# Semaphores for the saved pool products, and the adaLN reduction slots on the tensor engine, in the layer-0 input projection

A Trainium2 kernel in raw Bass, reviewed for correctness before it was run.

## The reference

~~~python
import math
import jax, jax.numpy as jnp
from jax import lax
import numpy as np
D_MODEL = 1024
BATCH = 1
SEQ = 1024
DEPTH = 2
SSM_HEADS = 16
SSM_HEAD_DIM = 64
SSM_INNER = SSM_HEADS * SSM_HEAD_DIM
SSM_GROUPS = 2
SSM_STATE = 128
SSM_CONV = 5
SSM_CHUNK = 128
SSM_XBC = SSM_INNER + 2 * SSM_GROUPS * SSM_STATE
POOL_WIDTH = D_MODEL
POOL_WINDOWS = (2, 4, 8, 16)
POOL_GROUP = POOL_WIDTH // len(POOL_WINDOWS)
EVEN_IN = SSM_INNER + SSM_XBC + 2 * SSM_HEADS + POOL_WIDTH
EVEN_MIX = SSM_INNER + POOL_WIDTH
ATT_HEADS = 8
ATT_HEAD_DIM = 64
ATT_BLOCK = 128
REL_BUCKETS = 32
REL_MAX_DIST = 128
FF = 2816
FF_CONV = 3
EPS = 1e-6
N_EVEN = (DEPTH + 1) // 2
N_ODD = DEPTH // 2
kernel_name = 'hybrid_ssd_pool_diffattn_encoder'
def rmsnorm(x, g):
    xf = x.astype(jnp.float32)
    y = xf * lax.rsqrt(jnp.mean(xf * xf, axis=-1, keepdims=True) + EPS)
    return (y * g.astype(jnp.float32)).astype(x.dtype)
def dwconv(x, w, b):
    width = w.shape[0]
    y = lax.conv_general_dilated(
        x, w[:, None, :].astype(x.dtype), window_strides=(1,),
        padding=[(width // 2, width // 2)],
        dimension_numbers=('NWC', 'WIO', 'NWC'),
        feature_group_count=x.shape[-1])
    return y + b.astype(x.dtype)
def segsum_exp(a):
    cs = jnp.cumsum(a, axis=-1)
    diff = cs[..., :, None] - cs[..., None, :]
    t = a.shape[-1]
    mask = jnp.tril(jnp.ones((t, t), dtype=bool))
    return jnp.exp(jnp.where(mask, diff, -jnp.inf))
def ssd_scan(x, dt, A, Bm, Cm):
    b, l, h, p = x.shape
    g, n = Bm.shape[-2:]
    r = h // g
    L = SSM_CHUNK
    c = l // L
    xd = (x * dt[..., None]).reshape(b, c, L, g, r, p)
    Bc = Bm.reshape(b, c, L, g, n)
    Cc = Cm.reshape(b, c, L, g, n)
    a = (dt * A).reshape(b, c, L, g, r).transpose(0, 3, 4, 1, 2)
    a_cs = jnp.cumsum(a, axis=-1)
    Lmat = segsum_exp(a)
    y_diag = jnp.einsum('bclgn,bcsgn,bgrcls,bcsgrp->bclgrp', Cc, Bc, Lmat, xd)
    decay_states = jnp.exp(a_cs[..., -1:] - a_cs)
    states = jnp.einsum('bclgn,bgrcl,bclgrp->bcgrpn', Bc, decay_states, xd)
    states = jnp.concatenate([jnp.zeros_like(states[:, :1]), states], axis=1)
    decay_chunk = segsum_exp(jnp.pad(a_cs[..., -1], ((0, 0), (0, 0), (0, 0), (1, 0))))
    states = jnp.einsum('bgrzc,bcgrpn->bzgrpn', decay_chunk, states)[:, :-1]
    y_off = jnp.einsum('bclgn,bcgrpn,bgrcl->bclgrp', Cc, states, jnp.exp(a_cs))
    return (y_diag + y_off).reshape(b, l, h, p)
def multiscale_pool(u):
    bsz, s, _ = u.shape
    cs = jnp.pad(jnp.cumsum(u.astype(jnp.float32), axis=1), ((0, 0), (1, 0), (0, 0)))
    pos = jnp.arange(s)
    outs = []
    for gi, w in enumerate(POOL_WINDOWS):
        lo = jnp.clip(pos - w // 2, 0, s)
        hi = jnp.clip(pos - w // 2 + w, 0, s)
        seg = cs[:, :, gi * POOL_GROUP:(gi + 1) * POOL_GROUP]
        cnt = (hi - lo).astype(jnp.float32)
        outs.append((seg[:, hi] - seg[:, lo]) / cnt[None, :, None])
    mean = jnp.concatenate(outs, axis=-1)
    return (mean - u.astype(jnp.float32)).astype(u.dtype)
def even_mixer(h, w_in, conv_w, conv_b, dt_bias, a_log, d_skip, ssm_norm, pool_w, pool_scale, w_out):
    bsz, s, _ = h.shape
    proj = h @ w_in
    z, xbc, dt_raw, u = jnp.split(
        proj, [SSM_INNER, SSM_INNER + SSM_XBC, SSM_INNER + SSM_XBC + 2 * SSM_HEADS], axis=-1)
    xbc = jax.nn.silu(dwconv(xbc, conv_w, conv_b))
    xs, Bm, Cm = jnp.split(xbc, [SSM_INNER, SSM_INNER + SSM_GROUPS * SSM_STATE], axis=-1)
    xs = xs.astype(jnp.float32).reshape(bsz, s, SSM_HEADS, SSM_HEAD_DIM)
    Bm = Bm.astype(jnp.float32).reshape(bsz, s, SSM_GROUPS, SSM_STATE)
    Cm = Cm.astype(jnp.float32).reshape(bsz, s, SSM_GROUPS, SSM_STATE)
    dt = jax.nn.softplus(dt_raw.astype(jnp.float32) + dt_bias.astype(jnp.float32).reshape(-1))
    dt_f, dt_b = dt[..., :SSM_HEADS], dt[..., SSM_HEADS:]
    A = -jnp.exp(a_log.astype(jnp.float32))
    flip = lambda t: jnp.flip(t, axis=1)
    y_f = ssd_scan(xs, dt_f, A[0], Bm, Cm)
    y_b = flip(ssd_scan(flip(xs), flip(dt_b), A[1], flip(Bm), flip(Cm)))
    y = y_f + y_b + xs * d_skip.astype(jnp.float32)[:, None]
    y = y.reshape(bsz, s, SSM_INNER)
    y = rmsnorm(y * jax.nn.silu(z.astype(jnp.float32)), ssm_norm).astype(h.dtype)
    pg = multiscale_pool(u).reshape(bsz, s, len(POOL_WINDOWS), POOL_GROUP)
    yp = jnp.einsum('bsgc,gcd->bsgd', pg, pool_w).reshape(bsz, s, POOL_WIDTH) * pool_scale
    return jnp.concatenate([y, yp.astype(h.dtype)], axis=-1) @ w_out
def t5_bucket(rel):
    half = REL_BUCKETS // 2
    max_exact = half // 2
    ret = (rel > 0).astype(jnp.int32) * half
    n = jnp.abs(rel)
    nf = jnp.maximum(n, 1).astype(jnp.float32)
    large = max_exact + (jnp.log(nf / max_exact) / math.log(REL_MAX_DIST / max_exact)
                         * (half - max_exact)).astype(jnp.int32)
    large = jnp.minimum(large, half - 1)
    return ret + jnp.where(n < max_exact, n, large)
def odd_mixer(h, w_qkv, lam_q1, lam_k1, lam_q2, lam_k2, subln, w_o, rel_table, layer_idx):
    bsz, s, _ = h.shape
    H, dh = ATT_HEADS, ATT_HEAD_DIM
    q, k, v = jnp.split(h @ w_qkv, 3, axis=-1)
    q = q.reshape(bsz, s, H, 2, dh)
    k = k.reshape(bsz, s, H, 2, dh)
    v = v.reshape(bsz, s, H, 2 * dh)
    lam_init = 0.8 - 0.6 * math.exp(-0.3 * layer_idx)
    f32 = jnp.float32
    lam = (jnp.exp(jnp.sum(lam_q1.astype(f32) * lam_k1.astype(f32)))
           - jnp.exp(jnp.sum(lam_q2.astype(f32) * lam_k2.astype(f32))) + lam_init)
    nblk = s // ATT_BLOCK
    qb = jnp.moveaxis(q.reshape(bsz, nblk, ATT_BLOCK, H, 2, dh), 1, 0)
    kpos = jnp.arange(s)
    scale = dh ** -0.5
    def block(args):
        qi, i = args
        qpos = i * ATT_BLOCK + jnp.arange(ATT_BLOCK)
        bias = rel_table[t5_bucket(kpos[None, :] - qpos[:, None])]
        bias = bias.transpose(2, 0, 1).astype(f32)
        sc = jnp.einsum('bqhmd,bkhmd->bhmqk', qi, k).astype(f32) * scale + bias[None, :, None]
        p = jax.nn.softmax(sc, axis=-1)
        a = p[:, :, 0] - lam * p[:, :, 1]
        return jnp.einsum('bhqk,bkhe->bqhe', a.astype(v.dtype), v)
    o = lax.map(block, (qb, jnp.arange(nblk)))
    o = jnp.moveaxis(o, 0, 1).reshape(bsz, s, H, 2 * dh)
    o = rmsnorm(o, subln) * (1.0 - lam_init)
    return o.reshape(bsz, s, H * 2 * dh) @ w_o
def conv_glu(h, w_up, conv_w, conv_b, w_down):
    gate, val = jnp.split(h @ w_up, 2, axis=-1)
    gate = dwconv(gate, conv_w, conv_b)
    return (jax.nn.silu(gate) * val) @ w_down
def setup_inputs(seed: int = 0) -> dict:
    key = jax.random.key(seed)
    ks = iter(jax.random.split(key, 40))
    nrm = lambda shape, sc: jax.random.normal(next(ks), shape, jnp.float32) * sc
    D = D_MODEL
    x = nrm((BATCH, SEQ, D), 1.0)
    c = nrm((BATCH, D), 1.0)
    norm_g = 1.0 + nrm((DEPTH, 4, D), 0.05)
    w_ada = nrm((DEPTH, D, 6 * D), 0.5 * D ** -0.5)
    b_ada = nrm((DEPTH, 6 * D), 0.02)
    e_w_in = nrm((N_EVEN, D, EVEN_IN), D ** -0.5)
    e_conv_w = nrm((N_EVEN, SSM_CONV, SSM_XBC), SSM_CONV ** -0.5)
    e_conv_b = nrm((N_EVEN, SSM_XBC), 0.02)
    dt0 = jnp.exp(jax.random.uniform(next(ks), (N_EVEN, 2, SSM_HEADS), jnp.float32,
                                     math.log(1e-3), math.log(1e-1)))
    e_dt_bias = dt0 + jnp.log(-jnp.expm1(-dt0))
    e_a_log = jnp.log(jax.random.uniform(next(ks), (N_EVEN, 2, SSM_HEADS), jnp.float32, 1.0, 16.0))
    e_d_skip = 1.0 + nrm((N_EVEN, SSM_HEADS), 0.1)
    e_ssm_norm = 1.0 + nrm((N_EVEN, SSM_INNER), 0.05)
    e_pool_w = nrm((N_EVEN, len(POOL_WINDOWS), POOL_GROUP, POOL_GROUP), POOL_GROUP ** -0.5)
    e_pool_scale = 1.0 + nrm((N_EVEN, POOL_WIDTH), 0.1)
    e_w_out = nrm((N_EVEN, EVEN_MIX, D), EVEN_MIX ** -0.5)
    o_w_qkv = nrm((N_ODD, D, 3 * D), D ** -0.5)
    o_lam_q1 = nrm((N_ODD, ATT_HEAD_DIM), 0.1)
    o_lam_k1 = nrm((N_ODD, ATT_HEAD_DIM), 0.1)
    o_lam_q2 = nrm((N_ODD, ATT_HEAD_DIM), 0.1)
    o_lam_k2 = nrm((N_ODD, ATT_HEAD_DIM), 0.1)
    o_subln = 1.0 + nrm((N_ODD, 2 * ATT_HEAD_DIM), 0.05)
    o_w_o = nrm((N_ODD, D, D), D ** -0.5)
    rel_table = nrm((REL_BUCKETS, ATT_HEADS), 0.5)
    f_w_up = nrm((DEPTH, D, 2 * FF), D ** -0.5)
    f_conv_w = nrm((DEPTH, FF_CONV, FF), FF_CONV ** -0.5)
    f_conv_b = nrm((DEPTH, FF), 0.02)
    f_w_down = nrm((DEPTH, FF, D), FF ** -0.5)
    return {'x': x, 'c': c, 'norm_g': norm_g, 'w_ada': w_ada, 'b_ada': b_ada,
            'e_w_in': e_w_in, 'e_conv_w': e_conv_w, 'e_conv_b': e_conv_b,
            'e_dt_bias': e_dt_bias, 'e_a_log': e_a_log, 'e_d_skip': e_d_skip,
            'e_ssm_norm': e_ssm_norm, 'e_pool_w': e_pool_w, 'e_pool_scale': e_pool_scale,
            'e_w_out': e_w_out, 'o_w_qkv': o_w_qkv, 'o_lam_q1': o_lam_q1, 'o_lam_k1': o_lam_k1,
            'o_lam_q2': o_lam_q2, 'o_lam_k2': o_lam_k2, 'o_subln': o_subln, 'o_w_o': o_w_o,
            'rel_table': rel_table, 'f_w_up': f_w_up, 'f_conv_w': f_conv_w,
            'f_conv_b': f_conv_b, 'f_w_down': f_w_down}
def reference(x, c, norm_g, w_ada, b_ada, e_w_in, e_conv_w, e_conv_b, e_dt_bias, e_a_log,
              e_d_skip, e_ssm_norm, e_pool_w, e_pool_scale, e_w_out, o_w_qkv, o_lam_q1,
              o_lam_k1, o_lam_q2, o_lam_k2, o_subln, o_w_o, rel_table, f_w_up, f_conv_w,
              f_conv_b, f_w_down):
    cs = jax.nn.silu(c)
    for i in range(DEPTH):
        mod = (cs @ w_ada[i] + b_ada[i])[:, None, :]
        shift1, scale1, gate1, shift2, scale2, gate2 = jnp.split(mod, 6, axis=-1)
        hm = rmsnorm(x, norm_g[i, 0]) * (1.0 + scale1) + shift1
        if i % 2 == 0:
            e = i // 2
            out = even_mixer(hm, e_w_in[e], e_conv_w[e], e_conv_b[e], e_dt_bias[e], e_a_log[e],
                             e_d_skip[e], e_ssm_norm[e], e_pool_w[e], e_pool_scale[e], e_w_out[e])
        else:
            o = i // 2
            out = odd_mixer(hm, o_w_qkv[o], o_lam_q1[o], o_lam_k1[o], o_lam_q2[o], o_lam_k2[o],
                            o_subln[o], o_w_o[o], rel_table, i)
        x = x + gate1 * rmsnorm(out, norm_g[i, 1])
        hf = rmsnorm(x, norm_g[i, 2]) * (1.0 + scale2) + shift2
        x = x + gate2 * rmsnorm(conv_glu(hf, f_w_up[i], f_conv_w[i], f_conv_b[i], f_w_down[i]),
                                norm_g[i, 3])
    return x
_drawn_inputs = setup_inputs
def setup_inputs(seed=0):
    import zlib
    import numpy as np
    out = dict(_drawn_inputs(seed))
    spreads = {}
    factors = {'e_conv_b': 7.799,
     'e_d_skip': 6.274,
     'e_ssm_norm': 4.872,
     'o_lam_q2': 3.059,
     'o_subln': 3.936,
     'f_conv_b': 7.906}
    for name, (base, spread) in spreads.items():
        noise = np.random.default_rng([zlib.crc32(name.encode()), seed]).standard_normal(out[name].shape)
        drawn = base * np.exp(spread * noise) if base else spread * noise
        out[name] = __import__('jax').numpy.asarray(drawn.astype(out[name].dtype))
    for name, factor in factors.items():
        out[name] = (out[name] * factor).astype(out[name].dtype)
    return out
~~~

## The kernel before

This version failed with a semaphore race:

~~~text
SemaphoreRace: Activation (I-10435) waits for semaphore $158 yp_saved0 >= 48, which can be met by Pool (I-16437) (incremented it to 48) and also by Pool (I-16444) (incremented it to 64): on hardware the wait may pass after either.
~~~

Parts that the change does not touch are left out, as marked.

~~~python
from contextlib import ExitStack
import numpy as np
import concourse.bass as bass
from concourse import mybir
P = 128
SEQ = 1024
D = 1024
KT = D // P
CH = SEQ // P
HALF = 512
SSM_HEADS, SSM_HEAD_DIM, SSM_GROUPS, SSM_STATE = 16, 64, 2, 128
HPG = SSM_HEADS // SSM_GROUPS
SSM_XBC = 1024 + 2 * SSM_GROUPS * SSM_STATE
POOL_WINDOWS = (2, 4, 8, 16)
ATT_HEADS, ATT_DH = 8, 64
FF = 2816
EPS = 1e-6
LAM_INIT = 0.8 - 0.6 * float(np.exp(-0.3))
MASKED = -float(2 ** 100)
STRIP = 2048 - P
F32 = mybir.dt.float32
F32R = mybir.dt.float32r
ALU = mybir.AluOpType
ACT = mybir.ActivationFunctionType
ds = bass.ds
P_BADA, P_C, P_SSMN, P_PSC, P_SUBLN = 0, 96, 104, 112, 120
P_NG, P_CW = 0, 64
P_FCW, P_FCB, P_CB = 0, 66, 110
U_DT, U_U, U_XS, U_Z = 0, 1, 9, 21
U_OUTB, U_OUTA = 29, 37
U_FFN0, U_ATT, U_WO, U_FFN1 = 45, 111, 135, 143
U_END = 209
ADA_START, ADA_XS, ADA_Z, ADA_END = 8, 24, 34, 48
ADA_PE, ADA_POOL, ADA_DVE = (0, 1, 4), (2, 6), (3, 5, 7)
ADA_IN_XS = (1, 1, 1, 1, 1, 0, 1, 1, 1, 1, 1, 0)
def build(nc, io, out):
    ctx = ExitStack()
    with ctx:
        base = (nc.sbuf_base + 31) // 32 * 32
        KB = 1024
        def at(name, kb, shape, dt=F32):
            return nc.alloc_sbuf_tensor_at(name, shape, dt, offset=base + int(kb * KB))
        def sem(name):
            return ctx.enter_context(nc.semaphore(name))
        X = at("x_res", 0, [P, KT, SEQ])
# ... lines 46 to 50 left out
        AR = 120
        sq_sum = at("square_sum", AR + 36.25, [P, SEQ])
        sq = at("squares", AR + 40.5, [P, 2, SEQ])
        O = at("mix_out", AR + 49, [P, KT, SEQ])
# ... lines 55 to 62 left out
        CPW = 1028
        cp = at("conv_in", AR + 64, [P, 2, CPW])
        ca = at("conv_acc", AR + 72.25, [P, 2, SEQ])
        UPW = 1040
        up = at("pool_in", AR, [P, 2, UPW])
        ta = at("pool_a", AR + 8.25, [P, 2, UPW])
        tb = at("pool_b", AR + 16.5, [P, 2, UPW])
        pg = at("pool_g", AR + 25, [P, 2, SEQ])
        pool_w = at("pool_w", AR + 33, [P, 8, 256])
        edge = at("pool_edge", AR + 41, [P, 4, 16])
        dt_row = at("dt_rows", AR + 42, [P, SEQ])
        MS = AR + 82
# ... lines 75 to 87 left out
        NR = ADA_END - ADA_START
        pick = at("pick_row", MS + 5.25, [P, 2 * NR - 1])
        pG = ctx.enter_context(nc.psum_tensor("psum_gemm", [P, 2, 1024], F32))
        pM = ctx.enter_context(nc.psum_tensor("psum_misc", [P, 2, 1024], F32))
        def scratch(name, shape):
            return nc.dram_tensor(name, shape, F32, kind="Internal").ap()
        z_dram = scratch("z_scratch", [KT, P, SEQ])
        yp_dram = scratch("yp_scratch", [KT, P, SEQ])
        acc_dram = scratch("acc_scratch", [KT, P, SEQ])
        o_dram = scratch("o_scratch", [ATT_HEADS, P, SEQ])
# ... lines 98 to 126 left out
        s_ypm, s_ype = sem("yp_product"), sem("yp_evacuated")
        s_yps = [sem("yp_saved0"), sem("yp_saved1")]
        s_dts = sem("dt_saved")
        s_cch, s_conv, s_silu = sem("conv_step"), sem("conv_done"), sem("silu_done")
        s_zs = [sem("z_saved0"), sem("z_saved1")]
# ... lines 132 to 149 left out
        def gemm_tile(pe, u0, ps, nk=KT, cw=P, m=0, rh=None, rl=None, k_wait=None, ks=None):
            s = u0 % 2
            for k in ks or range(nk):
                if k_wait:
                    k_wait(k)
# ... lines 155 to 169 left out
        KIND = "xOOXOXOXO"
        add_p = [sum({"x": 0, "O": 0, "X": 1}[c] for c in KIND[:e]) for e in range(10)]
        add_v = [sum({"x": KT - 1, "O": KT - 1, "X": 4}[c] for c in KIND[:e]) for e in range(10)]
        splits = [sum(KIND[f] in "xX" or f == 1 for f in range(e)) for e in range(10)]
        LO_POOL = 5
        def o_squares_act(act, e, ready):
# ... lines 176 to 217 left out
        RES_POOL = (0, 3, 6)
# ... lines 219 to 258 left out
        def norm(who, eng, e, src, a, b, between=None):
            between = between or (lambda eng: None)
            n = splits[e]
            def lo(k, done):
# ... lines 263 to 374 left out
        def in_cols(u):
            if u < U_U:
                return 1024 + SSM_XBC + 32 - P
            if u < U_XS:
                return 1024 + SSM_XBC + 32 + pool_tile(u - U_U) * P
            if u < U_Z:
                return 1024 + (u - U_XS) * P
            return (u - U_Z) * P
        def ada_of(u):
            if u < U_U:
                return []
            if u < U_XS:
                return [ADA_START + 2 * (u - U_U), ADA_START + 2 * (u - U_U) + 1]
            if u < U_Z:
                b = ADA_XS + sum(ADA_IN_XS[:u - U_XS])
                return list(range(b, b + ADA_IN_XS[u - U_XS]))
            return [ADA_Z + 2 * (u - U_Z), ADA_Z + 2 * (u - U_Z) + 1] if u < U_OUTB - 1 else []
        block = ctx.enter_context(nc.Block())
        def sp_program(sp):
# ... lines 394 to 431 left out
            for u in range(0, U_OUTB):
                if u + 3 < U_OUTB:
                    load_unit(sp, u + 3, 0, unit_src(w_in, 0, 8, in_cols(u + 3), P))
                elif u + 3 < U_OUTB + 2:
                    load_unit(sp, u + 3, 0, unit_src(w_out, 8, 8, (u + 3 - U_OUTB) * P, P))
                for b in ada_of(u + 1) if u + 1 < U_OUTB else ():
                    ada_load(sp, b)
            stream_rest(sp)
# ... lines 440 to 460 left out
                load_unit(sp, U_WO + j, 0, unit_src(io["o_w_o"][0], 0, 8, j * P, P))
            ffn_stream(sp, 1, U_FFN1)
        def ffn_stream(sp, layer, u0):
            wu, wd = io["f_w_up"][layer], io["f_w_down"][layer]
            with sp.Fori(0, 5) as i:
                for j in range(12):
                    u = u0 + j
                    s = u % 2
                    sp.wait_ge(s_lo, u - 1 + 12 * i)
                    if j < 8:
                        src = unit_src(wu, 0, 8, (j % 2) * FF + (j // 2) * P + i * 512, P)
                    else:
                        src = unit_src(wd, i * 4, 4, (j - 8) * 256, 256)
                    sp.dma_start(w_raw[:, s, :].rearrange("p (k c) -> p k c", k=src.shape[1]), src
                                 ).then_inc(s_loaded[s], 16)
            for j in range(4):
                load_unit(sp, u0 + 60 + j, 0, unit_src(wu, 0, 8, (j % 2) * FF + (20 + j // 2) * P, P))
            for j in range(2):
                load_unit(sp, u0 + 64 + j, 0, unit_src(wd, 20, 2, j * 512, 512))
        def setup_pool(pool):
            pool.memset(ident[:], 0.0).then_inc(s_ident, 1)
            pool.memset(ones[:], 1.0).then_inc(s_ident, 1)
            pool.memset(eps[:], EPS).then_inc(s_ident, 1)
            for n, first in enumerate((s_gev, s_vev, s_dev[0], s_dev[1])):
                pool.memset(credit[:, n:n + 1], 0.0).then_inc(first, 1)
            pool.memset(pick[:], 0.0).then_inc(s_ident, 1)
            pool.wait_ge(s_ident, 4)
            pool.memset(pick[:, NR - 1:NR], 1.0).then_inc(s_ident, 1)
            pool.affine_select(out=ident[:], in_=ident[:], compare_op=ALU.not_equal, fill=1.0, base=0,
                               pattern=[[-1, P]], channel_multiplier=1).then_inc(s_ident, 1)
            pool.wait_ge(s_fc, 4)
            pool.dma_start(f_dram, frow[:]).then_inc(s_fs, 16)
            pool.wait_ge(s_cs, 1)
            for b in ADA_POOL:
                ada_pool(pool, b)
            pool.wait_ge(s_small, 1)
        PR = (121, 124, 122, 66)
        def setup_pe(pe):
            pe.wait_ge(s_ident, 6)
            pe.wait_ge(s_par, 16 * 11)
            for t in range(4):
                last = pe.transpose(pM[:, 0, t * P:t * P + PR[t]], rows[0:PR[t], t, :], ident[0:PR[t], 0:PR[t]])
            last.then_inc(s_parT, 1)
            pe.wait_ge(s_lam, 1)
            pe.matmul(pG[:, 0, 0:2], ones[0:64, :], lamv[0:64, 4:6], start=True, stop=True).then_inc(s_f, 1)
            pe.wait_ge(s_lexp, 1)
            pe.wait_ge(s_atl, 96)
            for n in range(4):
                pe.matmul(pG[0:8, n // 2, (n % 2) * HALF:(n % 2) * HALF + HALF], relt[:], onehot[:, n * HALF:(n + 1) * HALF],
                          start=True, stop=True).then_inc(s_f, 1)
            for j in range(KT):
                if j % 4 == 0:
                    pe.wait_ge(s_xin[j // 4], 16)
                if j < 2:
                    pe.wait_ge(s_fc, 2 * j + 2)
                else:
                    pe.wait_ge(s_xC, j - 1)
                for c in range(CH):
                    last = pe.transpose(pG[:, j % 2, c * P:(c + 1) * P], xin[:, c, j * P:(j + 1) * P], ident[:])
                last.then_inc(s_xT, 1)
            pe.wait_ge(s_cs, 1)
            for b in (0, 1):
                ada_direct_pe(pe, b)
            pe.wait_ge(s_addV, KT - 1)
            sums_pe(pe, O[:, 0])
        def setup_act(act):
            act.wait_ge(s_parC, 4)
            act.activation(cs_c[:], par[:, 0, P_C:P_C + 8], ACT.Silu).then_inc(s_cs, 1)
            act.wait_ge(s_f, 1)
            act.activation(nlam[:, 1:3], pG[:, 0, 0:2], ACT.Exp).then_inc(s_lexp, 1)
            x_squares_act(act, lambda k: act.wait_ge(s_xC, k + 1))
        def setup_dve(dve):
            dve.wait_ge(s_parT, 1)
            for t in range(4):
                dve.tensor_copy(par[:, t, 0:PR[t]], pM[:, 0, t * P:t * P + PR[t]]).then_inc(s_parC, 1)
            dve.wait_ge(s_atl, 96)
            lv = lamv[0:64, 0:4].rearrange("p (a b) -> p a b", b=2)
            dve.tensor_tensor(lamv[0:64, 4:6], lv[:, :, 0], lv[:, :, 1], ALU.mult).then_inc(s_lam, 1)
            dve.wait_ge(s_lexp, 1)
            dve.scalar_tensor_tensor(nlam[:, 0:1], nlam[:, 2:3], -LAM_INIT, nlam[:, 1:2], ALU.add, ALU.subtract
                                     ).then_inc(s_lam, 1)
            dve.wait_ge(s_parC, 4)
            dve.tensor_scalar(nlam[:, 4:5], par[:, 0, P_SUBLN:P_SUBLN + 1], 1.0 - LAM_INIT, None, ALU.mult
                              ).then_inc(s_lam, 1)
            for n in range(4):
                dve.wait_ge(s_f, n + 2)
                dve.tensor_scalar(frow[:, n * HALF:(n + 1) * HALF], pG[0:8, n // 2, (n % 2) * HALF:(n % 2) * HALF + HALF],
                                  -1.0, None, ALU.mult).then_inc(s_fc, 1)
            for j in range(KT):
                dve.wait_ge(s_xT, j + 1)
                dve.tensor_copy(X[:, j], pG[:, j % 2]).then_inc(s_xC, 1)
            for k in range(1, KT):
                if k >= 2:
                    dve.wait_ge(s_addV, k - 1)
                add_squares(dve, 0, 0, k, s_addV)
            ada_dve(dve, ADA_DVE[0])
        def ada_direct_pe(pe, b):
            w = ada_src(pe, b)
            for m in range(2):
                for k in range(KT):
                    last = pe.matmul(pM[:, 1, 512 + 2 * b + m:513 + 2 * b + m], w[:, k, m * P:(m + 1) * P], cs_c[:, k:k + 1],
                                     start=(k == 0), stop=(k == KT - 1), skip_group_check=True)
            last.then_inc(s_red, 1)
        def ada_first_pe(pe):
            for b in range(2, ADA_START):
                if b in ADA_PE:
                    ada_direct_pe(pe, b)
                else:
                    ada_pe(pe, b)
        def first_split_act(act):
            split_hi(act, 0)
            split_hi(act, 1)
        def first_mods_dve(dve):
            ada_dve(dve, ADA_DVE[1])
            for u in range(2):
                split_lo(dve, u)
            ada_dve(dve, ADA_DVE[2])
            dve.wait_ge(s_red, ADA_START)
            dve.wait_ge(s_parC, 4)
            dve.tensor_tensor(mods[:, 0:16], pM[:, 1, 512:528], par[:, 0, 0:16], ALU.add).then_inc(s_mods, 1)
            dve.wait_ge(s_mods, 1)
            scale_coef(dve, 0, 0)
            dve.wait_ge(s_small, 1)
        def scale_coef(dve, layer, half):
            m = mods[:, layer * 48 + half * 24 + 8:layer * 48 + half * 24 + 16]
            g = par[:, 1, P_NG + layer * 32 + half * 16:P_NG + layer * 32 + half * 16 + 8]
            dve.scalar_tensor_tensor(coef[:, layer * 4 + half * 2], m, 1.0, g, ALU.add, ALU.mult).then_inc(s_small, 1)
        def gate_coef(dve, layer, half):
            m = mods[:, layer * 48 + half * 24 + 16:layer * 48 + half * 24 + 24]
            g = par[:, 1, P_NG + layer * 32 + half * 16 + 8:P_NG + layer * 32 + half * 16 + 16]
            dve.tensor_tensor(coef[:, layer * 4 + half * 2 + 1], m, g, ALU.mult).then_inc(s_small, 1)
        def ev_in_wait(pe, q, i=0):
            if q >= 2:
                pe.wait_ge(s_evin[q % 2], q // 2 + i)
        def inproj_pe(pe):
            def unit(u, hook=None):
                pe.wait_ge(s_lo, u + 1)
                ev_in_wait(pe, u)
                gemm_tile(pe, u, pG[:, u % 2], rh=Hh, rl=Hl, k_wait=hook).then_inc(s_used, 1)
            def pool_product(n):
                pe.wait_ge(s_pg, 2 * (n + 1))
                g = 3 - n
                for m in range(2):
                    for n in range(2):
                        q = 4 * (3 - g) + 2 * m + n
                        if q >= 3:
                            pe.wait_ge(s_ype, q - 2)
                        for k in range(2):
                            last = pe.matmul(pM[:, (q % 3) // 2, (q % 3) % 2 * HALF:(q % 3) % 2 * HALF + HALF],
                                             pool_w[:, 2 * g + k, m * P:(m + 1) * P],
                                             pg[:, k, n * HALF:(n + 1) * HALF], start=(k == 0), stop=(k == 1))
                        last.then_inc(s_ypm, 1)
            def hook_of(u):
                def hook(k):
                    if k == 4:
                        for b in ada_of(u - 2)[U_XS <= u - 2 < U_Z and 0 or 1:]:
                            ada_pe(pe, b)
                    if k == 5 and u == U_XS:
                        pool_product(3)
                    if k == 7 and not U_XS <= u - 1 < U_Z:
                        for b in ada_of(u - 1)[:1]:
                            ada_pe(pe, b)
                return hook
            pe.wait_ge(s_fc, 4)
            unit(0, hook=normed(pe, 0))
            for u in range(1, U_XS):
                unit(u, hook=hook_of(u))
                if u == 3:
                    pe.wait_ge(s_pconst, 32)
                if u >= 3 and u % 2 == 1:
                    pool_product((u - 3) // 2)
            for u in range(U_XS, U_OUTB):
                unit(u, hook=hook_of(u))
            for b in ada_of(U_OUTB - 2)[1:]:
                ada_pe(pe, b)
        def inproj_act(act):
            act.wait_ge(s_used, 1)
            act.activation(dt_row[96:128, :], pG[96:128, 0, :], ACT.Copy).then_inc(s_evin[0], 1)
            split_hi(act, 2)
            def yp_evac(q):
                g, m, n = 3 - q // 4, (q // 2) % 2, q % 2
                act.wait_ge(s_ypm, q + 1)
                t = (ca, tb)[q >= 12]
                if 4 <= q < 12 and n == 0:
                    act.wait_ge(s_yps[m], 16 * (q // 4))
                act.activation(t[:, m, n * HALF:(n + 1) * HALF],
                               pM[:, (q % 3) // 2, (q % 3) % 2 * HALF:(q % 3) % 2 * HALF + HALF], ACT.Copy,
                               scale=par[:, 0, P_PSC + 2 * g + m:P_PSC + 2 * g + m + 1]).then_inc(s_ype, 1)
            act.wait_ge(s_init, 4)
            for j in range(8):
                u = U_U + j
                act.wait_ge(s_used, u + 1)
                split_hi(act, u + 2)
                if j >= 2:
                    act.wait_ge(s_pg, j - 1)
                act.activation(up[:, j % 2, 8:8 + SEQ], pG[:, u % 2], ACT.Copy).then_inc(s_evin[u % 2], 1)
                if u >= 3 and u % 2 == 1:
                    for q in range(4):
                        yp_evac(4 * ((u - 3) // 2) + q)
            for q in range(4):
                yp_evac(12 + q)
            def silu(j):
                act.wait_ge(s_conv, j + 1)
                if j == 4:
                    act.wait_ge(s_yps[0], 64)
                    act.wait_ge(s_yps[1], 64)
                act.activation(xbc[:, j], ca[:, j % 2], ACT.Silu).then_inc(s_silu, 1)
            for j in range(12):
                u, s = U_XS + j, j % 2
                act.wait_ge(s_used, u + 1)
                split_hi(act, u + 2)
                act.activation(cp[:, s, 2:2 + SEQ], pG[:, u % 2], ACT.Copy).then_inc(s_evin[u % 2], 1)
                act.wait_ge(s_evin[u % 2], u // 2 + 1)
                if j >= 2:
                    act.wait_ge(s_silu, j - 1)
                else:
                    act.wait_ge(s_yps[s], 48)
                act.activation(ca[:, s], cp[:, s, 0:SEQ], ACT.Identity, bias=par[:, 2, P_CB + j:P_CB + j + 1],
                               scale=par[:, 1, P_CW + j:P_CW + j + 1]).then_inc(s_tap, 1)
                if j:
                    silu(j - 1)
            for j in range(8):
                u = U_Z + j
                s = j % 2
                act.wait_ge(s_used, u + 1)
                split_hi(act, u + 2)
                if j == 0:
                    silu(11)
                if j >= 2:
                    act.wait_ge(s_zs[s], 16 * (j // 2))
                act.activation(cp[:, s, 0:SEQ], pG[:, u % 2], ACT.Silu).then_inc(s_evin[u % 2], 1)
        def inproj_dve(dve):
            for s in range(2):
                dve.memset(up[:, s, 0:8], 0.0).then_inc(s_init, 1)
                dve.memset(up[:, s, 8 + SEQ:UPW], 0.0).then_inc(s_init, 1)
                dve.memset(cp[:, s, 0:2], 0.0).then_inc(s_init, 1)
                dve.memset(cp[:, s, 2 + SEQ:CPW], 0.0).then_inc(s_init, 1)
            dve.wait_ge(s_init, 8)
            split_lo(dve, 2)
            dve.wait_ge(s_pconst, 32)
            e = 0
            adds = 0
            for j in range(8):
                u, s, g = U_U + j, j % 2, 3 - j // 2
                adds += g + 1
                w = (ta, tb)[g % 2]
                split_lo(dve, u + 2)
                for b in ada_of(u)[:1 if j >= 4 else 2]:
                    ada_dve(dve, b)
                dve.wait_ge(s_win, adds)
                dve.tensor_tensor(w[:, s, 8:16], w[:, s, 8:16], edge[:, g, 0:8], ALU.mult).then_inc(s_edge, 1)
                dve.tensor_tensor(w[:, s, SEQ:SEQ + 8], w[:, s, SEQ:SEQ + 8], edge[:, g, 8:16], ALU.mult
                                  ).then_inc(s_edge, 1)
                e += 2
                dve.wait_ge(s_edge, e)
                if j >= 2:
                    dve.wait_ge(s_ypm, 4 * (j // 2))
                dve.scalar_tensor_tensor(pg[:, s], w[:, s, 8:8 + SEQ], 1.0 / POOL_WINDOWS[g],
                                         up[:, s, 8:8 + SEQ], ALU.mult, ALU.subtract).then_inc(s_pg, 1)
                for b in ada_of(u)[1 if j >= 4 else 2:]:
                    ada_dve(dve, b)
            for j in range(12):
                u, s = U_XS + j, j % 2
                split_lo(dve, u + 2)
                dve.wait_ge(s_tap, j + 1)
                for k in range(1, 5):
                    if k > 1:
                        dve.wait_ge(s_cch, 3 * j + k - 1)
                    dve.scalar_tensor_tensor(ca[:, s], cp[:, s, k:k + SEQ], par[:, 1, P_CW + k * 12 + j:P_CW + k * 12 + j + 1],
                                             ca[:, s], ALU.mult, ALU.add).then_inc(s_cch if k < 4 else s_conv, 1)
                for b in ada_of(u):
                    ada_dve(dve, b)
            for j in range(8):
                split_lo(dve, U_Z + j + 2)
                for b in ada_of(U_Z + j):
                    ada_dve(dve, b)
            dve.wait_ge(s_red, ADA_END)
            dve.tensor_copy(ada_r[1][0:NR, :], pM[0:NR, 1, 512:768]).then_inc(s_mods, 1)
        def inproj_pool(pool):
            pool.wait_ge(s_init, 8)
            pool.wait_ge(s_evin[0], 1)
            pool.dma_start(dt_dram, dt_row[96:128, :]).then_inc(s_dts, 16)
            adds = 0
            for j in range(8):
                u, s, g = U_U + j, j % 2, 3 - j // 2
                pool.wait_ge(s_evin[u % 2], u // 2 + 1)
                if j >= 2:
                    pool.wait_ge(s_pg, j - 1)
                for lv, (src, dst, off, lo, hi) in enumerate(((up, ta, None, 1, 1040), (ta, tb, 1, 2, 1039),
                                                              (tb, ta, 2, 4, 1037), (ta, tb, 4, 8, 1032))[:g + 1]):
                    l, r = (lo - 1, lo) if off is None else (lo - off, lo + off)
                    n = hi - lo
                    if lv:
                        pool.wait_ge(s_win, adds)
                    pool.tensor_tensor(dst[:, s, lo:hi], src[:, s, l:l + n], src[:, s, r:r + n], ALU.add
                                       ).then_inc(s_win, 1)
                    adds += 1
                if u >= 3 and u % 2 == 1:
                    yp_save(pool, (u - 3) // 2)
            yp_save(pool, 3)
            for j in range(8):
                u = U_Z + j
                pool.wait_ge(s_evin[u % 2], u // 2 + 1)
                pool.dma_start(z_dram[j], cp[:, j % 2, 0:SEQ]).then_inc(s_zs[j % 2], 16)
            for s in range(2):
                pool.wait_ge(s_zs[s], 64)
                pool.wait_ge(s_yps[s], 64)
            pool.wait_ge(s_dts, 16)
        def yp_save(pool, n):
            for m in range(2):
                pool.wait_ge(s_ype, 4 * n + 2 * m + 2)
                pool.dma_start(yp_dram[2 * (3 - n) + m], (ca, tb)[n == 3][:, m, 0:SEQ]).then_inc(s_yps[m], 16)
        s_ypl = [sem("o_loaded_first"), sem("o_loaded_rest")]
        LOAD_A = 3
        def load_tiles(pool, dst, dram, n=KT):
            for part, (k0, k1) in enumerate(((0, LOAD_A), (LOAD_A, n))):
                pool.dma_start(dst[:, k0:k1], dram[k0:k1].rearrange("k p s -> p k s")).then_inc(s_ypl[part], 16)
        s_oh, s_ol = sem("split_hi_done"), sem("split_lo_done")
        s_evb, s_accs = sem("outb_evacuated"), [sem("acc_saved0"), sem("acc_saved1")]
        def split_O_act(act, n):
            for k in range(KT):
                if k in (0, LOAD_A):
                    act.wait_ge(s_ypl[k > 0], 16 * (n + 1))
                act.activation(Hh[:, k], O[:, k], ACT.Copy).then_inc(s_oh, 1)
        def split_O_dve(dve, n):
            for k in range(KT):
                dve.wait_ge(s_oh, KT * n + k + 1)
                dve.tensor_tensor(Hl[:, k], O[:, k], Hh[:, k].bitcast(F32), ALU.subtract).then_inc(s_ol, 1)
        def gemm8_pe(pe, u0, ev, k_wait=None):
            def body(i, s):
                pe.wait_ge(s_lo, u0 + s + 1 + 2 * i)
                gemm_tile(pe, u0 + s, pG[:, s], rh=Hh, rl=Hl, k_wait=k_wait if i is first else None
                          ).then_inc(s_used, 1)
            first = 0
            body(first, 0)
            body(first, 1)
            with pe.Fori(1, 4) as i:
                for s in range(2):
                    pe.wait_ge(ev, s - 1 + 2 * i)
                    body(i, s)
        def outb_pe(pe):
            gemm8_pe(pe, U_OUTB, s_evb, lambda k: pe.wait_ge(s_ol, k + 1))
            pe.wait_ge(s_mods, 2)
            for m in range(2):
                mm = pe.transpose(pM[:, 0, m * NR:(m + 1) * NR], ada_r[1][0:NR, m * P:(m + 1) * P], ident[0:NR, 0:NR])
            mm.then_inc(s_red, 1)
        def outb_act(act):
            split_O_act(act, 0)
            act.wait_ge(s_ol, KT)
            for j in range(8):
                act.wait_ge(s_used, U_OUTB + j + 1)
                if j >= 2:
                    act.wait_ge(s_accs[j % 2], 16 * (j // 2))
                act.activation(O[:, j % 2], pG[:, j % 2], ACT.Copy).then_inc(s_evb, 1)
                split_hi(act, U_OUTB + j + 2)
        def outb_dve(dve):
            split_O_dve(dve, 0)
            for j in range(8):
                split_lo(dve, U_OUTB + j + 2)
            dve.wait_ge(s_red, ADA_END + 1)
            for m in range(2):
                dve.tensor_tensor(mods[:, 16:96].rearrange("p (r m) -> p r m", m=2)[:, :, m], pM[:, 0, m * NR:(m + 1) * NR],
                                  par[:, 0, 16:96].rearrange("p (r m) -> p r m", m=2)[:, :, m], ALU.add).then_inc(s_mods, 1)
            dve.wait_ge(s_mods, 4)
            for l in range(2):
                for h in range(2):
                    if (l, h) != (0, 0):
                        scale_coef(dve, l, h)
                    gate_coef(dve, l, h)
        def outb_pool(pool):
            load_tiles(pool, O, yp_dram)
            for j in range(8):
                pool.wait_ge(s_evb, j + 1)
                pool.dma_start(acc_dram[j], O[:, j % 2]).then_inc(s_accs[j % 2], 16)
            for s in range(2):
                pool.wait_ge(s_accs[s], 64)
        xS = at("x_S", 32, [P, CH, 1024])
        yS = at("y_S", 64, [P, CH, 1024])
        BS = at("B_S", AR + 48, [P, CH, 256])
        Gm = at("G_scores", AR + 56, [P, 2, SEQ])
        tri = at("tri", AR + 64, [P, 2, P])
        mask = at("mask", AR + 65, [P, 2, P])
        maskR = at("mask_r", AR + 66, [P, 2, P], F32R)
        identR = at("ident_r", AR + 67, [P, P], F32R)
        T2 = at("cs_rows", AR + 68, [64, SEQ], F32R)
        csb = at("exp_bias", AR + 72, [P, CH, 32])
        dtT = at("dt_T", AR + 73, [32, SEQ])
        sel = at("sel", AR + 77, [64, 32])
        selR = at("sel_r", AR + 77.25, [64, 32], F32R)
        dskip = at("d_skip", AR + 77.5, [P, 16])
        dtb = at("dt_bias", AR + 77.625, [P, 32])
        alog = at("a_log", AR + 77.75, [P, 32])
        dtS = at("dt_S", AR + 78, [P, CH, 32])
        offE = at("off_decay", AR + 79, [P, CH, 32])
        wS = at("state_weight", AR + 80, [P, CH, 32])
        dec = at("chunk_decay", AR + 81, [P, CH, 32])
        sp_ = at("softplus", 64, [P, 8, 256])
        aS = at("a_S", 72, [P, CH, 32])
        csS = at("cs_S", 73, [P, CH, 32])
        totS = at("tot_S", 74, [P, CH, 32])
        arg = at("exp_args", 75, [P, 2, CH, 32])
        w0 = at("w0", 77, [P, CH, 32])
        E_ = at("decays", AR, [P, 2, 2, SEQ])
        W_ = at("chunk_weights", AR + 16, [P, 4, SEQ])
        xw = at("x_w", AR, [P, 2, 1024])
        tmp = at("off_tmp", AR + 8, [P, 2, 1024])
        st = at("state", AR + 16, [P, 2, 1024])
        s_sdl, s_sc = sem("ssd_loaded"), sem("ssd_consts")
        s_xst, s_xsc = [sem("xs_T0"), sem("xs_T1")], [sem("xs_copied0"), sem("xs_copied1")]
        s_bt, s_bc = sem("B_transposed"), sem("B_copied")
        s_sp, s_spe, s_cs2, s_csc = (sem("softplus_steps"), sem("softplus_exp"),
                                                  sem("cumsum_done"), sem("cumsum_copied"))
        s_ex, s_T2h, s_T2l = (sem("decays_exp"), sem("cs_rows_hi"),
                                           sem("cs_rows_lo"))
        s_dif, s_exp, s_M, s_xd, s_y, s_yev = ([sem("diff0"), sem("diff1")], sem("exp_done"), sem("weights_done"),
                                               sem("forward_dt"), sem("y_done"), sem("y_evacuated"))
        s_sum = sem("directions_added")
        s_xw, s_Sp, s_st, s_off, s_tmp, s_yacc = ([sem("xw0"), sem("xw1")], [sem("S0"), sem("S1")],
                                                  [sem("st0"), sem("st1")], [sem("off0"), sem("off1")],
                                                  [sem("offtmp0"), sem("offtmp1")], sem("y_accumulated"))
        s_std2 = [sem("st_decayed0"), sem("st_decayed1")]
        s_yt, s_yz = sem("y_transposed"), sem("y_gated")
        s_acl = sem("acc_loaded")
        s_eva = sem("outa_evacuated")
        NC_CONST = 14
        def ssd1_pool(pool):
            pool.dma_start(dtT[:], dt_dram).then_inc(s_sdl, 16)
            pool.dma_start(dskip[:], io["e_d_skip"].to_broadcast([P, 16])).then_inc(s_sdl, 16)
            pool.dma_start(dtb[:], io["e_dt_bias"].rearrange("a b c -> a (b c)").to_broadcast([P, 32])).then_inc(s_sdl, 16)
            pool.dma_start(alog[:], io["e_a_log"].rearrange("a b c -> a (b c)").to_broadcast([P, 32])).then_inc(s_sdl, 16)
            pool.memset(tri[:], 1.0).then_inc(s_sc, 1)
            pool.memset(mask[:], 0.0).then_inc(s_sc, 1)
            pool.memset(sel[:], 0.0).then_inc(s_sc, 1)
            pool.wait_ge(s_sc, 3)
            for d in range(2):
                pool.affine_select(out=tri[:, d], in_=tri[:, d], compare_op=ALU.is_ge, fill=0.0, base=-d,
                                   pattern=[[1, P]], channel_multiplier=-1).then_inc(s_sc, 1)
            for d, sg in ((0, 1), (1, -1)):
                pool.affine_select(out=mask[:, d], in_=mask[:, d], compare_op=ALU.is_ge, fill=MASKED, base=0,
                                   pattern=[[sg, P]], channel_multiplier=-sg).then_inc(s_sc, 1)
            n = 7
            for half in range(2):
                for d in range(2):
                    pool.wait_ge(s_sc, n)
                    pool.affine_select(out=sel[:, 16 * d:16 * d + 16], in_=sel[:, 16 * d:16 * d + 16],
                                       compare_op=ALU.not_equal, fill=1.0 - 2.0 * d, base=-16 * d - 32 * half,
                                       pattern=[[-1, 16]], channel_multiplier=1).then_inc(s_sc, 1)
                    n += 1
            pool.wait_ge(s_sc, n)
            pool.tensor_copy(maskR[:], mask[:]).then_inc(s_sc, 1)
            pool.tensor_copy(identR[:], ident[:]).then_inc(s_sc, 1)
            pool.tensor_copy(selR[:], sel[:]).then_inc(s_sc, 1)
            assert n + 3 == NC_CONST
            pool.wait_ge(s_sdl, 64)
        def ssd1_pe(pe):
            for c in range(CH):
                s = c % 2
                if c >= 2:
                    pe.wait_ge(s_xsc[s], c // 2)
                for j in range(KT):
                    last = pe.transpose(pG[:, s, j * P:(j + 1) * P], xbc[:, j, c * P:(c + 1) * P], ident[:])
                last.then_inc(s_xst[s], 1)
                if c == 3:
                    pe.wait_ge(s_sdl, 64)
                    for cc in range(CH):
                        last = pe.transpose(pM[:, 0, cc * 32:(cc + 1) * 32], dtT[:, cc * P:(cc + 1) * P],
                                            ident[0:32, 0:32])
# ... lines 928 to 1342 left out
        NB = ATT_HEADS * CH
        QM = 18
        O_STD, O_STEP = 2, 4
# ... lines 1346 to 1364 left out
        def att_pe(pe):
# ... lines 1366 to 1376 left out
            def piece(lo, hi):
                while lo < hi:
# ... lines 1379 to 1381 left out
                    if i0 == 0:
                        if n == 0:
                            pe.wait_ge(s_lo, U_ATT + 3 * h + j + 1)
                        if n == 1 and j < 2 or n == 0 and j:
                            pe.wait_ge(s_kql, 4 * h + 2 * j + n)
                        elif n == 1:
# ... lines 1388 to 1667 left out
        LAST = ATT_HEADS - 1
# ... lines 1669 to 1783 left out
_INS = ['x', 'c', 'norm_g', 'w_ada', 'b_ada', 'e_w_in', 'e_conv_w', 'e_conv_b', 'e_dt_bias', 'e_a_log', 'e_d_skip',
# ... lines 1785 to 1799 left out
def kernel(**inputs):
# ... lines 1801 to 1804 left out
    for name, a in [(n, inputs[n]) for n in _INS] + list(shape_tables().items()):
        a = np.ascontiguousarray(a)
        arrays[f"in_{name}"] = a
        io[name] = nc.dram_tensor(f"in_{name}", a.shape, mybir.dt.from_np(a.dtype), kind="ExternalInput").ap()
    out = nc.dram_tensor("out_0", (1, SEQ, D), F32, kind="ExternalOutput").ap()
# ... lines 1810 to 1813 left out
~~~

## The change

The save of the last pooled group, which goes out of `tb`, is counted on `s_dts` together with the dt rows. `s_yps[m]` then counts only the three saves out of `ca`, so the convolution can wait for exactly those at 48. `silu(4)`, the first writer over `tb`, waits for `s_dts` at 48, and the Pool queue waits for the same totals before it reloads the products. The tensor engine's hook now takes each adaLN block of the convolution units two units after the vector engine prepares it.

~~~diff
--- before.py
+++ after.py
@@ -612,9 +612,9 @@
                         last.then_inc(s_ypm, 1)
             def hook_of(u):
                 def hook(k):
                     if k == 4:
-                        for b in ada_of(u - 2)[U_XS <= u - 2 < U_Z and 0 or 1:]:
+                        for b in ada_of(u - 2)[0 if U_XS <= u - 2 < U_Z else 1:]:
                             ada_pe(pe, b)
                     if k == 5 and u == U_XS:
                         pool_product(3)
                     if k == 7 and not U_XS <= u - 1 < U_Z:
@@ -661,10 +661,9 @@
                 yp_evac(12 + q)
             def silu(j):
                 act.wait_ge(s_conv, j + 1)
                 if j == 4:
-                    act.wait_ge(s_yps[0], 64)
-                    act.wait_ge(s_yps[1], 64)
+                    act.wait_ge(s_dts, 48)
                 act.activation(xbc[:, j], ca[:, j % 2], ACT.Silu).then_inc(s_silu, 1)
             for j in range(12):
                 u, s = U_XS + j, j % 2
                 act.wait_ge(s_used, u + 1)
@@ -763,14 +762,14 @@
                 pool.wait_ge(s_evin[u % 2], u // 2 + 1)
                 pool.dma_start(z_dram[j], cp[:, j % 2, 0:SEQ]).then_inc(s_zs[j % 2], 16)
             for s in range(2):
                 pool.wait_ge(s_zs[s], 64)
-                pool.wait_ge(s_yps[s], 64)
-            pool.wait_ge(s_dts, 16)
+                pool.wait_ge(s_yps[s], 48)
+            pool.wait_ge(s_dts, 48)
         def yp_save(pool, n):
             for m in range(2):
                 pool.wait_ge(s_ype, 4 * n + 2 * m + 2)
-                pool.dma_start(yp_dram[2 * (3 - n) + m], (ca, tb)[n == 3][:, m, 0:SEQ]).then_inc(s_yps[m], 16)
+                pool.dma_start(yp_dram[2 * (3 - n) + m], (ca, tb)[n == 3][:, m, 0:SEQ]).then_inc(s_dts if n == 3 else s_yps[m], 16)
         s_ypl = [sem("o_loaded_first"), sem("o_loaded_rest")]
         LOAD_A = 3
         def load_tiles(pool, dst, dram, n=KT):
             for part, (k0, k1) in enumerate(((0, LOAD_A), (LOAD_A, n))):
~~~

## The check

The check is the build for the chip, then a run in the instruction-level simulator with its race detector on. The run must end, and the outputs must be finite and agree with the reference within bounds. The ways it can end:

A. it passes
B. a data race: two accesses to the same memory (SBUF, PSUM or DRAM) that nothing orders, a PSUM bank conflict among them
C. a semaphore race: a wait that different increments can meet, or an increment or clear that is not ordered with a wait and can change what the wait sees
D. deadlock or hang: instructions wait on each other for ever, whether the build finds the cycle, the simulator stops, or the run times out
E. NaN or inf turns up in an output or on the way
F. wrong values: finite, but they differ from the reference by more than the check allows
G. a read of memory that was never written or still holds another tile's data, or an access out of bounds
H. the build refuses the kernel: no space, an operand or instruction that the hardware rules do not allow, or a check of the builder such as low-precision accumulation
I. the chip stops the program with an error

## The review, before the run

**`s_yps[m]`, the semaphore that failed.** Each now gets three increments (n = 0, 1, 2), 48 in all.
- `act.wait_ge(s_yps[m], 16 * (q // 4))` at q = 4 and 6 wants 16. The next save waits for `s_ype >= 4 * n + 2 * m + 2`, which is 6 or 8. ACT reaches those only after q = 5 or q = 7, so behind its own wait.
- The same holds for 32 at q = 8 and 10, against 10 and 12.
- The waits for 48 in the convolution and at Pool's end can be met only by the third save.

No wait for 64 remains in the code shown.

**`s_dts`.** It gets the dt row save (16) and the two `tb` saves, 48 in all. Both waits ask for 48, so all three transfers must have landed in whatever order they finish. `ssd1_pool` waits on the total of several DMAs in the same way (`s_sdl` 64). A wait for 16 left in an omitted line would not cover the `tb` saves; the only one shown became 48.

**Reuse of memory.**
- `ca[:, s]` is written at j = 0 and 1 after `s_yps[s] >= 48`, and later after `s_silu`.
- `tb` lies at AR+16.5 to AR+24.6. If `xbc` starts at AR, which the wait at j == 4 suggests, tile 4 is the first to touch it. The 48 on `s_dts` covers both saves.
- The dt rows at AR+42 would lie under tiles 10 and 11. The same wait now orders their DMA too.
- `up`, `ta`, `pg` and `pool_w` are done through `s_win`, `s_pg`, `s_ypm`, all of which ACT has seen by q = 15.
- `yp_evac(12)` overwrites `tb` after `s_pg >= 6`. The last two tiles' adds (j = 6, 7) write only `ta`.
- `outb_pool` reloads `yp_dram` after 48, 48 and 48, so all eight tiles are saved.

**The hook.** The old `cond and 0 or 1` is always 1, so one-element lists were cut to nothing and blocks 24 to 33 never ran. Now:
- Units 2 to 10 take 8 to 23.
- Unit 11 takes 24, and so on to unit 21, which takes 33. Units 16 and 22 take nothing at k == 4.
- Unit 22 at k == 7 takes 34. Unit 28 takes 45 and 46, and 47 follows the loop.

Each block runs once and in order. If each reduction increments `s_red` once, as `ada_direct_pe` does, it reaches 8 + 40 = `ADA_END`.

**Deadlock.** Assume `ada_r` holds two blocks.
- DVE prepares 24 after convolution 0, which needs unit 9; PE wants it in unit 11.
- Block 26 needs 24 consumed in unit 11, and convolution 2 already needs that unit.
- Block 35 needs 33, taken in unit 21, whose `split_lo` came at XS j = 10. Block 47 needs 45, taken in unit 28 at k == 4.
- `pool_product(3)` in unit 9 waits for `s_pg` 8. DVE reaches it after block 22, which needs only 20 from unit 8. Its q = 15 needs `s_ype` 13, which ACT gives without unit 9's result.

There is no cycle.

**PSUM.** Products use three banks of `pM`; the adaLN sums use only `pM[.., 1, 512:768]`, the fourth. The Trainium skill's PSUM page makes the bank × quadrant the unit of collision and of the flag clear, so groups interleaved with the GEMM in `pG` are safe.

**Convolution.** `s_cch` gives three steps per tile and the waits run 3j+1 to 3j+3. `cp` is rewritten only after `silu(j-2)` has seen `s_conv`. The z saves alternate on `s_zs` with the next save behind ACT's wait.

**Numerics and shapes** do not change. The new mods sum takes all 40 rows.

**Least trust:** the handover into `outb_pool`. Nothing shown orders DVE's work on block 47 before `load_tiles(pool, O, yp_dram)`. If the omitted adaLN staging lies under `O`, an omitted line must order it. The diff leaves that part alone.

Chances: A 70%, B 10%, C 6%, D 6%, E 1%, F 4%, G 1%, H 1%, I 1%.

Forecast: A

## The result

The version passed the check. It also gave the right result on a Trainium2 chip.

## Why

**What the earlier run settles.** The version before stopped at ACT's wait for `yp_saved0 >= 48`, which increments to 48 or to 64 could meet. Code order shows how. In `inproj_act`, ACT runs `yp_evac(12 + q)` for four trips and only then enters the convolution loop, where trips 0 and 1 carry `act.wait_ge(s_yps[s], 48)`. By then it has given the `s_ype` counts 14 and 16 that `yp_save(pool, 3)` waits for. So the fourth save on each semaphore could land before ACT waited for the third.

**Why `s_yps` holds now.** The save with n == 3 counts on `s_dts`. Each `s_yps[m]` therefore gets 16, 32, 48 and no more, and 48 has one source. The smaller waits were sound already: ACT waits for 16 at q = 4 and q = 6, and the second saves need `s_ype` 6 and 8, which ACT gives only behind those waits. The waits for 32 at q = 8 and q = 10 stand likewise before 10 and 12.

**Why the shared `s_dts` holds.** Three transfers add 16 each: the dt rows, and two from `tb`. The two from `tb` may be in flight together, so a count of 32 would not say which of them had landed. Both waits shown ask for the full 48. The Trainium skill's page "DMA: Bandwidth & Descriptors" describes the danger: with two DMAs sharing a semaphore, early completions of one can fill the other's count.

Small slips to look for (not run):
- `pool.wait_ge(s_dts, 16)` left as it was: that count does not cover the two `tb` saves. The reload would then rest on Pool's waits on `s_evin` in the z loop, which ACT raises behind its own wait for 48.
- Either wait for 64 on `s_yps` left in place: nothing raises it past 48, so the waiter would never go on.
- `silu(4)` waiting for 32 on `s_dts`: the third transfer might still be reading.

**Reuse behind the waits.** `act.wait_ge(s_dts, 48)` stands before `silu(4)`, where the old code waited for all product saves. It now covers the `tb` saves and the dt rows. `ca[:, s]` is first rewritten after its own 48. `tb` may be overwritten at q = 12 because `pool_product(3)` waits for `s_pg` 8, and the last two trips of Pool's adds, with g = 0, write only `ta`. All eight tiles of `yp_dram` are saved before `outb_pool` loads them, since Pool ends the phase with 48, 48 and 48.

**The hook.** In `[U_XS <= u - 2 < U_Z and 0 or 1:]` the `and 0` is falsy, so the bound was always 1. Convolution units have at most one block each, so their slices were empty, and the `k == 7` branch excludes them. Blocks 24 to 33 had no place in the PE order. If each `ada_pe` adds one to `s_red`, the increments in the PE order were ten fewer than the `ADA_END` that DVE waits for. The earlier run stopped on the race, so no run above shows this fault. With the conditional expression, units 11 to 21 take 24 to 33, and every block is taken once.

**Not settled.** The bodies of `ada_pe` and `ada_dve` and the place of `xbc` and of the adaLN staging are in lines left out. No run above separates the two repairs.

## On a chip

On the chip a DMA's count climbs by parts as its engines finish, so a wait on a semaphore shared by several DMAs can pass early if it asks for less than their total. Waiting for the full total of 48 closes that by the code and by the Trainium skill's page "DMA: Bandwidth & Descriptors". The one chip result reported was right, which does not show every possible timing.

## The review in hindsight

The forecast was right. The deciding step was to ask of each wait whether the next increment stands behind it: "ACT reaches those only after q = 5 or q = 7, so behind its own wait." With the fourth increment gone from `s_yps`, the waits for 48 had one source, and the count of three transfers on `s_dts` showed that the fault had not simply moved there.

The second useful step was to evaluate the old slice bound and list the blocks unit by unit through 47, rather than take the rewrite as cosmetic.

One sentence is too broad: "No wait for 64 remains in the code shown." It holds for `s_yps`, the subject of its paragraph; `s_zs`, `s_accs` and `s_sdl` still have waits for 64, all unchanged. The place named as least trusted, the handover into `outb_pool`, caused no failure. It rests on lines left out, and the review said so as a condition.

## What to carry to other kernels

When a wait asks for less than the final total of a semaphore that DMAs raise, check that the next DMA on it cannot start until the waiter has passed or the counted DMAs have been waited for; if it can, give the later increments another semaphore, for example, or wait for the full total. After moving increments, recount every wait on both semaphores: the old one may now ask for more than ever comes, the new one for an intermediate value. Where several DMAs share a semaphore and may be in flight together, wait only for their full total.
